# A change to a kernel

A Trainium2 kernel in Tile for eight cores. Each change is traced through the code before it is run; then its result is given, and at the end why.

## The inputs

From the reference program:

~~~python
D_MODEL = 1024
BATCH = 1
SEQ = 512
DEPTH = 1
HEAD_DIM = 64
D_MIX = D_MODEL
D_MIX_A = D_MIX // 2
D_MIX_B = D_MIX - D_MIX_A
N_HEADS_A = D_MIX_A // HEAD_DIM
DIFF_QK_DIM = HEAD_DIM // 2
N_HEADS_B = D_MIX_B // HEAD_DIM
GQA_GROUP = 4
N_KV_B = N_HEADS_B // GQA_GROUP
D_FF = ((8 * D_MODEL // 3 + 127) // 128) * 128
GRID_W = 64
ROPE_THETA = 10000.0
ROPE_AXIS_DIM = HEAD_DIM // 2
N_BUCKETS = 32
MAX_DISTANCE = 128
Q_BLOCK = 128
EPS = 1e-6
COLS_QA = N_HEADS_A * 2 * DIFF_QK_DIM
COLS_KA = N_HEADS_A * 2 * DIFF_QK_DIM
COLS_VA = N_HEADS_A * HEAD_DIM
COLS_QB = N_HEADS_B * HEAD_DIM
COLS_KB = N_KV_B * HEAD_DIM
COLS_VB = N_KV_B * HEAD_DIM
D_IN_PROJ = COLS_QA + COLS_KA + COLS_VA + COLS_QB + COLS_KB + COLS_VB
kernel_name = "hybrid_diffattn_gqa_axialrope_macaron"
_first_inputs = setup_float32
_narrow_inputs = setup_float32
~~~

The reference program's inputs, by name, type and shape, before any split over the cores:

~~~text
x: bfloat16 [1, 512, 1024]
ffn1_norm: bfloat16 [1, 1024]
ffn1_w_gate: bfloat16 [1, 1024, 2816]
ffn1_w_up: bfloat16 [1, 1024, 2816]
ffn1_w_down: bfloat16 [1, 2816, 1024]
mix_norm: bfloat16 [1, 1024]
w_in: bfloat16 [1, 1024, 2304]
lambda_q1: bfloat16 [1, 32]
lambda_k1: bfloat16 [1, 32]
lambda_q2: bfloat16 [1, 32]
lambda_k2: bfloat16 [1, 32]
diff_subln: bfloat16 [1, 64]
q_norm: bfloat16 [1, 64]
k_norm: bfloat16 [1, 64]
rel_bias: bfloat16 [32, 8]
w_out: bfloat16 [1, 1024, 1024]
ffn2_norm: bfloat16 [1, 1024]
ffn2_w_gate: bfloat16 [1, 1024, 2816]
ffn2_w_up: bfloat16 [1, 1024, 2816]
ffn2_w_down: bfloat16 [1, 2816, 1024]
final_norm: bfloat16 [1024]
~~~

## The kernel

This version passes the check below. Parts that the changes do not touch are left out, as marked.

~~~python
import math
from contextlib import ExitStack
import numpy as np
import ml_dtypes
import concourse.bass as bass
from concourse import mybir
F32 = mybir.dt.float32
BF = mybir.dt.bfloat16
HF = mybir.dt.float16
AF = mybir.ActivationFunctionType
OP = mybir.AluOpType
AX = mybir.AxisListType
# ... lines 13 to 24 left out
def _consts():
    bf, hf = ml_dtypes.bfloat16, np.float16
    c = {}
    ident = np.eye(128)
    blk = np.zeros((128, 128))
    blk[:64, :64] = 1
    blk[64:, 64:] = 1
    sel2 = np.zeros((128, 4, 128))
    for R in range(8):
        for q in range(16):
            for h in range(4):
                sel2[R * 16 + q, h, (R // 4) * 64 + q * 4 + h] = 1
    c["cb"] = np.concatenate([blk, ident[::-1]], axis=1).astype(bf)
    c["cs"] = sel2.reshape(128, 512).astype(bf)
    rot = np.zeros((128, 128))
    for i in range(0, 128, 2):
        rot[i + 1, i] = -1.0
        rot[i, i + 1] = 1.0
    pos = np.arange(512)
    inv = 10000.0 ** (-np.arange(0, 32, 2, dtype=np.float32) / 32)
    ang = np.concatenate([(pos // 64)[:, None] * inv, (pos % 64)[:, None] * inv], axis=1)
    ang = np.repeat(ang, 2, axis=1).T
    sel1 = np.zeros((128, 32))
    for R in range(8):
        for q in range(16):
# ... lines 50 to 56 stand in the diff
    large = np.minimum(large, 15)
    bk = np.where(rel > 0, 16, 0) + np.where(n < 8, n, large)
    c["coh"] = (bk[None, :] == np.arange(32)[:, None]).astype(bf)
    c["cpair"] = np.kron(np.eye(32), np.ones((4, 4))).astype(np.float32)
    return c
def kernel(tc, ins, outs):
    with tc.manual_schedule():
        _body(tc, ins, outs)
def _emit_scheduled(ops, free, lat=0.2):
    by = {o["name"]: o for o in ops}
    users = {n: [] for n in by}
    for o in ops:
        for d in o["deps"]:
            users[d].append(o["name"])
    prio = {}
    def rank(n):
        if n not in prio:
            prio[n] = by[n]["dur"] + max((rank(u) + lat for u in users[n]), default=0.0)
        return prio[n]
    for n in by:
        rank(n)
    for n in by:
        prio[n] += by[n]["boost"]
    free = dict(free)
    eng_free, end, left, order, pend = {}, {}, set(by), [], []
    now = 0.0
    while left:
        for t, tag in [p for p in pend if p[0] <= now + 1e-9]:
            free[tag] += 1
            pend.remove((t, tag))
        started = False
        for n in sorted(left, key=lambda n: (-prio[n], n)):
            o = by[n]
            if eng_free.get(o["eng"], 0.0) > now + 1e-9:
                continue
            if any(d not in end or end[d] + (lat if by[d]["eng"] != o["eng"] else 0.05) > now + 1e-9 for d in o["deps"]):
                continue
            if any(free[a] < 1 for a in o["alloc"]):
                continue
            for a in o["alloc"]:
                free[a] -= 1
            end[n] = now + o["dur"]
            eng_free[o["eng"]] = end[n]
            for a in o["free"]:
                pend.append((end[n] + lat, a))
            order.append(n)
            left.remove(n)
# ... lines 104 to 109 stand in the diff
    nc = tc.nc
    out = outs[0]
    V, A, T, G, SP = nc.vector, nc.scalar, nc.tensor, nc.gpsimd, nc.sync
    cst = _consts()
    with ExitStack() as es:
        wp = es.enter_context(tc.sbuf_pool(name="wp", bufs=1))
        sb = es.enter_context(tc.sbuf_pool(name="sb", bufs=1))
        wk = es.enter_context(tc.sbuf_pool(name="wk", bufs=4))
        ps = es.enter_context(tc.psum_pool(name="ps", bufs=1))
        def bank(shape, dtype=F32, name="bank"):
            return ps.tile(shape, dtype, tag="bank", bufs=6, name=name)
        def aux(shape, dtype=F32, name="aux"):
            return ps.tile(shape, dtype, tag="aux", bufs=2, name=name)
# ... lines 123 to 125 left out
        def const(name, dt, eng, after=None):
            arr = cst[name]
            d = nc.inline_tensor(arr, name=name)
            tl = sb.tile(list(arr.shape), dt, name=name)
            i = eng.dma_start(out=tl[:], in_=d[:])
            if after is not None:
                sync_dep(i, after)
            return tl
        A.preload_act_table_set("natural_log_exp_and_others")
        wz = sb.tile([128, 512], BF, name="wz")
        V.memset(wz[:], 0.0)
        grow = sb.tile([24, 128], BF, name="grow")
        G.dma_start(out=grow[0:8, :], in_=ins["ffn1_norm"][0].rearrange("(c p) -> c p", p=128))
        ident = sb.tile([128, 128], BF, name="ident")
        G.memset(ident[:], 0.0)
        G.affine_select(out=ident[:], in_=ident[:], compare_op=OP.not_equal, fill=1.0, base=0,
                        pattern=[[-1, 128]], channel_multiplier=1)
        rb = sb.tile([32, 1], BF, name="rb")
        G.dma_start(out=rb[:], in_=ins["rel_bias"][:, :])
        coh = const("coh", BF, G)
        G.dma_start(out=grow[8:16, :], in_=ins["mix_norm"][0].rearrange("(c p) -> c p", p=128))
        G.dma_start(out=grow[16:24, :], in_=ins["ffn2_norm"][0].rearrange("(c p) -> c p", p=128))
        xt = [sb.tile([128, 1024], BF, name=f"x{t}") for t in range(2)]
        SP.dma_start(out=xt[0][:], in_=ins["x"][0, 0:128, :])
        SP.dma_start(out=xt[1][:], in_=ins["x"][0, 128:256, :])
        wgu1 = wp.tile([128, 8, 1408], BF, name="wgu1", tag="wgu")
        def load_gu(dst, wg, wu, groups, first=None):
            for lo, hi in groups:
                r = slice(lo * 128, hi * 128)
                q = [SP.dma_start(out=dst[:, lo:hi, 0:704], in_=wg[0, r, :].rearrange("(c p) f -> p c f", p=128)),
                     SP.dma_start(out=dst[:, lo:hi, 768:1408], in_=wu[0, r, 0:640].rearrange("(c p) f -> p c f", p=128))]
                if hi == 8:
                    q.append(SP.dma_start(out=dst[:, :, 704:768], in_=wu[0, :, 640:704].rearrange("(c p) f -> p c f", p=128)))
# ... lines 159 to 161 left out
        def load_d(dst, wd):
            SP.dma_start(out=dst[:, 0:5, :], in_=wd[0, 0:640, :].rearrange("(b p) d -> p b d", p=128))
            SP.dma_start(out=dst[64:128, 5, :], in_=wd[0, 640:704, :])
        load_gu(wgu1, ins["ffn1_w_gate"], ins["ffn1_w_up"], ((0, 1), (1, 2), (2, 4), (4, 6), (6, 8)))
        ones = sb.tile([128, 128], BF, name="ones")
        G.memset(ones[:], 1.0)
        wd1 = wp.tile([128, 6, 1024], BF, name="wd1")
        G.memset(wd1[0:64, 5, :], 0.0)
        load_d(wd1, ins["ffn1_w_down"])
        sel1 = const("csel", HF, SP)[:]
        pid = SP.partition_id()
        kvo = SP.snap((pid // 4) * 64)
        ho = SP.snap(pid * 64)
        wi = wp.tile([128, 8, 384], BF, name="wi")
        w_in = ins["w_in"][0]
        for k, off in enumerate([ho, 512 + ho, 1536 + ho, 2048 + kvo, 1024 + ho, 2176 + kvo]):
            SP.dma_start(out=wi[:, :, k * 64:(k + 1) * 64],
                         in_=w_in[:, bass.ds(off, 64)].rearrange("(c p) f -> p c f", p=128))
        epst = sb.tile([128, 2], F32, name="epst")
        G.memset(epst[:, 0:1], EPS)
        G.memset(epst[:, 1:2], EPS / 16)
        ones32 = sb.tile([128, 128], F32, name="ones32")
        G.memset(ones32[:], 1.0)
        e0 = sb.tile([128, 1], F32, name="e0")
        G.memset(e0[:], 1.0 / 128)
        gsf = sb.tile([128, 1], F32, name="gsf")
        G.memset(gsf[64:128], 1.0)
        wd2 = wp.tile([128, 6, 1024], BF, name="wd2")
        G.memset(wd2[0:64, 5, :], 0.0)
        hT = sb.tile([128, 6, 256], HF, name="hT")
        G.memset(hT[0:64, 5, :], 0.0)
        h2 = sb.tile([128, 6, 256], BF, name="h2")
        G.memset(h2[0:64, 5, :], 0.0)
        lamv = sb.tile([128, 4, 32], BF, name="lamv")
        for k, nm in enumerate(["lambda_q1", "lambda_k1", "lambda_q2", "lambda_k2"]):
            G.dma_start(out=lamv[:, k, :], in_=ins[nm][0:1, :].broadcast_to([128, 32]))
        gqk = sb.tile([128, 1], BF, name="gqk")
        G.dma_start(out=gqk[0:64], in_=ins["q_norm"][0].rearrange("(p o) -> p o", o=1))
        G.dma_start(out=gqk[64:128], in_=ins["k_norm"][0].rearrange("(p o) -> p o", o=1))
        gsl = sb.tile([128, 1], BF, name="gsl")
        G.dma_start(out=gsl[0:64], in_=ins["diff_subln"][0].rearrange("(p o) -> p o", o=1))
# ... lines 203 to 212 stand in the diff
        def warm(n, name):
            pw = bank([128, 512], name=name)
            for _ in range(n):
                T.matmul(pw[:], lhsT=wz[:, 0:128], rhs=wz[:], start=True, stop=True, skip_group_check=True)
        warm(6, "pw0")
        ss0 = sb.tile([128, 2], F32, name="ss0")
        junk = sb.tile([128, 1024], BF, name="junk", tag="junk0")
        junkv = sb.tile([128, 1024], BF, name="junkv", tag="junk1")
        A.activation(out=junk[:], in_=xt[0][:], func=AF.Square, accum_out=ss0[:, 0:1])
        xnT = sb.tile([128, 8, 256], HF, name="xnT")
        gT = sb.tile([128, 3, 8], F32, name="gT")
        pT = [bank([128, 4, 256], BF, name=f"pT{k}") for k in range(2)]
        for c in range(8):
            T.transpose(pT[c // 4][:, c % 4, 0:128], xt[0][:, c * 128:(c + 1) * 128], ident[:])
        pg = aux([128, 8], BF, name="pg")
        T.transpose(pg[:], grow[0:8, :], ident[0:8, 0:8])
        g1f = sb.tile([128, 8], F32, name="g1f")
        V.tensor_scalar(out=g1f[:], in0=pg[:], scalar1=1.0 / 16, scalar2=None, op0=OP.mult)
        for c in range(8):
            T.transpose(pT[c // 4][:, c % 4, 128:256], xt[1][:, c * 128:(c + 1) * 128], ident[:])
        for c in range(8):
            if c >= 4:
                A.activation(out=xnT[:, c, :], in_=pT[c // 4][:, c % 4, :], func=AF.Copy, scale=g1f[:, c:c + 1])
            else:
                V.tensor_scalar(out=xnT[:, c, :], in0=pT[c // 4][:, c % 4, :], scalar1=g1f[:, c:c + 1], scalar2=None, op0=OP.mult)
        V.tensor_tensor_reduce(out=junkv[:], in0=xt[1][:], in1=xt[1][:], scale=1.0, scalar=0.0,
                               op0=OP.mult, op1=OP.add, accum_out=ss0[:, 1:2])
        r0 = sb.tile([128, 2], F32, name="r0")
        lnexp(r0[:], ss0[:], 1.0 / 1024)
        A.preload_act_table_set("silu_and_others")
        r16 = sb.tile([128, 2], F32, name="r16")
        V.tensor_scalar(out=r16[:], in0=r0[:], scalar1=16.0, scalar2=None, op0=OP.mult)
        dg = sb.tile([128, 2, 128], F32, name="dg")
        for t in range(2):
            V.tensor_scalar(out=dg[:, t, :], in0=ident[:], scalar1=r16[:, t:t + 1], scalar2=None, op0=OP.mult)
        r128 = sb.tile([128, 2], F32, name="r128")
        V.tensor_scalar(out=r128[:], in0=r0[:], scalar1=128.0, scalar2=None, op0=OP.mult)
        def gu(acc, w, rhs, b, c):
            o = acc[b][:] if b < 5 else acc[b][:]
            if b < 5:
                T.matmul(o[:, 0:256], lhsT=w[:, c, b * 128:(b + 1) * 128], rhs=rhs(c),
                         start=(c == 0), stop=(c == 7), skip_group_check=True)
                T.matmul(o[:, 256:512], lhsT=w[:, c, 768 + b * 128:896 + b * 128], rhs=rhs(c),
                         start=False, stop=(c == 7), skip_group_check=True)
            else:
                T.matmul(o[:, 0:256], lhsT=w[:, c, 640:768], rhs=rhs(c),
                         start=(c == 0), stop=(c == 7), skip_group_check=True)
        def finish(acc, b, rbt, ht, hs):
            lo = 0 if b < 5 else 64
            n = 128 if b < 5 else 64
            tg = wk.tile([128, 256], F32, name="tg", tag="e0")
            V.tensor_tensor(out=tg[lo:128], in0=acc[b][0:n, 0:256], in1=rbt[0:n, :], op=OP.mult)
            s = wk.tile([128, 256], F32, name="sg", tag="e1")
            A.activation(out=s[lo:128], in_=tg[lo:128], func=AF.Silu)
            def second():
                u = acc[b][:, 256:512] if b < 5 else acc[b][64:128, 0:256]
                V.scalar_tensor_tensor(out=ht[lo:128, b, :], in0=s[lo:128], scalar=hs, in1=u, op0=OP.mult, op1=OP.mult)
            return second
        def swiglu(w, rhs, rbt, ht, hs, KO, M, mid):
            acc = [bank([128, 512], name=f"acc{b}") for b in range(6)]
            for c in range(KO):
                for b in range(5):
                    gu(acc, w, rhs, b, c)
                if c == M - 1:
                    mid()
            prev = None
            for b in range(6):
                for c in range(KO if b < 5 else 0, 8):
                    gu(acc, w, rhs, b, c)
                nxt = finish(acc, b, rbt, ht, hs)
                if prev is not None:
                    prev()
                prev = nxt
            prev()
        rb1 = sb.tile([128, 256], F32, name="rb1")
        gmx = sb.tile([128, 8, 1], F32, name="gmx")
        bvec = sb.tile([1, 1024], BF, name="bvec")
# ... lines 290 to 296 stand in the diff
            V.tensor_scalar(out=gmx[:, :, 0], in0=gT[:, 1, :], scalar1=1.0 / 16, scalar2=None, op0=OP.mult)
            prb = aux([128, 256], name="prb")
# ... lines 299 to 304 stand in the diff
                T.matmul(pbs[k][:], lhsT=rb[:], rhs=coh[:, k * 512:(k + 1) * 512], start=True, stop=True)
                A.activation(out=bvec[:, k * 512:(k + 1) * 512], in_=pbs[k][:], func=AF.Copy)
            SP.dma_start(out=bdram[:].rearrange("(o f) -> o f", o=1), in_=bvec[:])
            SP.dma_start(out=bw[:], in_=bass.AP(bdram, 0, [[1, 128], [1, 896]]))
        swiglu(wgu1, lambda c: xnT[:, c, :], rb1, hT, 0.25, 6, 3, mid1)
        A.preload_act_table_set("natural_log_exp_and_others")
        part1 = [[sb.tile([128, 512], HF, name=f"part1_{t}{d}", tag=f"part{t}{d}") for d in range(2)] for t in range(2)]
        rc1 = [[sb.tile([128, 512], HF, name=f"rc1_{t}{d}") for d in range(2)] for t in range(2)]
        hall = [[sb.tile([128, 8, 128], HF, name=f"hall{t}{k}") for k in range(2)] for t in range(2)]
        rall = [sb.tile([128, 8, 32], HF, name=f"rall{t}") for t in range(2)]
        oall = sb.tile([128, 8, 64], BF, name="oall")
# ... lines 316 to 328 left out
        x1p = [bank([128, 8, 2, 16], name=f"x1p{t}") for t in range(2)]
        x1v = [x1p[t][:].rearrange("p c a q -> p c (a q)") for t in range(2)]
        hnT = sb.tile([128, 2, 8, 32], HF, name="hnT")
        sq1 = sb.tile([128, 2, 8, 32], BF, name="sq1")
        x1s = sb.tile([128, 8, 64], F32, name="x1s")
        r1 = sb.tile([128, 2, 32], HF, name="r1")
        r1f = sb.tile([128, 2, 32], F32, name="r1f")
        rnat = sb.tile([128, 512], HF, name="rnat")
        bt = sb.tile([128, 896], F32, name="bt")
        gate = []
        def down1(t, d, bs, pd):
            for b in bs:
                T.matmul(pd[:], lhsT=hT[:, b, t * 128:(t + 1) * 128], rhs=wd1[:, b, d * 512:(d + 1) * 512],
                         start=(b == 0), stop=(b == 5))
        def share1(t, d, pd):
            V.scalar_tensor_tensor(out=part1[t][d][:], in0=pd[:], scalar=r128[:, t:t + 1],
                                   in1=xt[t][:, d * 512:(d + 1) * 512], op0=OP.mult, op1=OP.add)
            send(rc1[t][d], part1[t][d][:], rearrange="R (S q) f -> S (R q) f")
        def gather_x1(t):
            for c in range(8):
                T.matmul(x1p[t][:, c, :, :], lhsT=rc1[t][c // 4][:, (c % 4) * 128:(c % 4 + 1) * 128], rhs=sel1, start=True, stop=True, skip_group_check=True)
            for k in range(2):
                ck = slice(4 * k, 4 * k + 4)
                V.tensor_tensor(out=hnT[:, t, ck], in0=x1v[t][:, ck], in1=gmx[:, ck].broadcast_to([128, 4, 32]), op=OP.mult)
                send(hall[t][k], hnT[:, t, ck].rearrange("p c f -> p (c f)"), repeat="R p f -> S p R f")
            A.activation(out=sq1[:, t], in_=x1v[t], func=AF.Square, scale=1.0 / 16)
        def norm_x1(t):
            pss = aux([128, 32], name="pss1")
            for c in range(8):
                gate.append(T.matmul(pss[:], lhsT=ones, rhs=sq1[:, t, c, :], start=(c == 0), stop=(c == 7)))
            A.activation(out=r1f[:, t], in_=pss[:], func=AF.Ln, bias=epst[:, 1:2], scale=1.0 / 1024)
            A.activation(out=r1[:, t], in_=r1f[:, t], func=AF.Exp, scale=-0.5)
            send(rall[t], r1[:, t], repeat="R p f -> S p R f")
            for a in range(2):
                A.activation(out=x1s[:, :, (2 * a + t) * 16:(2 * a + t + 1) * 16], in_=x1v[t][:, :, a * 16:(a + 1) * 16], func=AF.Copy, scale=0.25)
        def nat_r(t):
            for a in range(2):
                V.tensor_copy(out=rnat[:, (2 * a + t) * 128:(2 * a + t + 1) * 128].rearrange("p (r i) -> p r i", r=8),
                              in_=rall[t][:].rearrange("p r (a i) -> p a r i", a=2)[:, a])
        def proj(p, k, t):
            po = p[:].rearrange("p (a t r i) -> p t a r i", a=2, t=2, r=8)[:, t]
            for c in range(8):
                T.matmul(po, lhsT=wi[:, c, k * 128:(k + 1) * 128],
                         rhs=hall[t][c // 4][:].rearrange("p r (c a i) -> p c a r i", a=2, i=16)[:, c % 4],
                         start=(c == 0), stop=(c == 7), skip_group_check=True)
        for t, d in ((0, 0), (0, 1), (1, 0)):
            pd = bank([128, 512], name="pd1")
            down1(t, d, range(6), pd)
            share1(t, d, pd)
        for h in range(2):
            hs = slice(512 + h * 256, 768 + h * 256)
            pd = bank([128, 256], name="pd1h")
            for b in range(6):
                T.matmul(pd[:], lhsT=hT[:, b, 128:256], rhs=wd1[:, b, hs], start=(b == 0), stop=(b == 5))
            V.scalar_tensor_tensor(out=part1[1][1][:, h * 256:(h + 1) * 256], in0=pd[:], scalar=r128[:, 1:2],
                                   in1=xt[1][:, hs], op0=OP.mult, op1=OP.add)
            if h == 0:
                gather_x1(0)
        send(rc1[1][1], part1[1][1][:], rearrange="R (S q) f -> S (R q) f")
        norm_x1(0)
        lsum = sb.tile([128, 2], F32, name="lsum")
        ljunk = sb.tile([128, 32], F32, name="ljunk")
        for k in range(2):
            V.tensor_tensor_reduce(out=ljunk[:], in0=lamv[:, 2 * k, :], in1=lamv[:, 2 * k + 1, :], scale=1.0, scalar=0.0,
                                   op0=OP.mult, op1=OP.add, accum_out=lsum[:, k:k + 1])
        lexp = sb.tile([128, 2], F32, name="lexp")
        A.activation(out=lexp[:], in_=lsum[:], func=AF.Exp)
# ... lines 396 to 403 stand in the diff
        pB = bank([128, 512], name="pB")
        proj(pA, 0, 0)
        gather_x1(1)
# ... lines 407 to 421 stand in the diff
            sync_dep(i, gate[-1])
        wgu2 = wp.tile([128, 8, 1408], BF, name="wgu2", tag="wgu")
        load_gu(wgu2, ins["ffn2_w_gate"], ins["ffn2_w_up"], ((0, 2), (2, 4), (4, 6), (6, 8)), gate[-1])
        x2z = sb.tile([128, 8, 2, 32, 4], BF, name="x2z")
# ... lines 426 to 451 stand in the diff
            def deco(f):
# ... lines 453 to 628 stand in the diff
        xs = [sb.tile([128, 2, 4, 4, 32], BF, name=f"xs{k}", tag=f"junk{k}") for k in range(2)]
        x2 = sb.tile([128, 8, 64], F32, name="x2")
        sq2 = sb.tile([128, 8, 64], BF, name="sq2")
        for k in range(2):
            for c0 in (4 * k, 4 * k + 2):
              for c in (c0, c0 + 1):
                for r in range(8):
                    gate.append(T.matmul(pYs[c // 2][:, c % 2, :], lhsT=wo[:, r, c * 128:(c + 1) * 128], rhs=oall[:, r, :],
                             start=(r == 0), stop=(r == 7), skip_group_check=True))
                if c == 0:
                    sync_dep(SP.dma_start(out=wd2[:, 0:2, :], in_=ins["ffn2_w_down"][0, 0:256, :].rearrange("(b p) d -> p b d", p=128)), gate[-8])
              for c in (c0, c0 + 1):
                V.scalar_tensor_tensor(out=xs[k][:, :, 0, c % 4, :], in0=pYs[c // 2][:, c % 2, :].rearrange("p (a t) -> p a t", a=2), scalar=gT[:, 2, c:c + 1],
                                       in1=x1g[:, c, :].rearrange("p (a t) -> p a t", a=2), op0=OP.mult, op1=OP.add)
            A.activation(out=xs[k][:, :, 3, :, :], in_=xs[k][:, :, 0, :, :], func=AF.Copy)
            for j in (1, 2):
                V.tensor_copy(out=xs[k][:, :, j, :, :], in_=xs[k][:, :, 0, :, :])
            send(xall[k], xs[k][:].rearrange("p a j c t -> p (a j) (c t)"), rearrange="R p S f -> S p R f")
            ck = slice(4 * k, 4 * k + 4)
            for m in (2 * k, 2 * k + 1):
                V.tensor_tensor(out=x2[:, 2 * m:2 * m + 2, :], in0=pYs[m][:], in1=x1s[:, 2 * m:2 * m + 2, :], op=OP.add)
            A.activation(out=sq2[:, ck, :], in_=x2[:, ck, :], func=AF.Square)
        for t in range(2):
            for a in range(2):
                for h in range(4):
                    G.tensor_copy(out=x2z[:, 2 * h:2 * h + 2, t, a * 16:(a + 1) * 16, h], in_=x2[:, 2 * h:2 * h + 2, (2 * a + t) * 16:(2 * a + t + 1) * 16])
# ... lines 655 to 660 left out
        def mid2():
            pss = aux([128, 64], name="pss2")
            for c in range(8):
                i = T.matmul(pss[:], lhsT=ones, rhs=sq2[:, c, :], start=(c == 0), stop=(c == 7))
            q = [SP.dma_start(out=wd2[64:128, 5, :], in_=ins["ffn2_w_down"][0, 640:704, :]),
                 SP.dma_start(out=wd2[:, 2:5, :], in_=ins["ffn2_w_down"][0, 256:640, :].rearrange("(b p) d -> p b d", p=128)),
                 SP.dma_start(out=gf[:], in_=bass.AP(ins["final_norm"], 0, [[0, 32], [256, 4], [1, 256]]))]
            late.extend([const("cs", BF, SP)[:], const("cpair", F32, SP)])
# ... lines 669 to 671 left out
            lnexp(r2[:], pss[:], 1.0 / 1024)
            A.preload_act_table_set("silu_and_others")
            rs2 = sb.tile([128, 2, 4, 32], F32, name="rs2")
            for j in range(4):
                (V if j % 2 else G).tensor_copy(out=rs2[:, :, j, :], in_=r2[:].rearrange("p (a t) -> p a t", a=2))
            send(rall2, rs2[:].rearrange("p a j t -> p (a j) t"), rearrange="R p S f -> S p R f")
# ... lines 678 to 684 left out
        V.tensor_scalar(out=rcol[:], in0=prc[:], scalar1=0.5, scalar2=None, op0=OP.mult)
# ... lines 686 to 734 left out
~~~

## The check

Each version is built for the chip and then run in the instruction-level simulator with its race detector on. The run must end, and the outputs must be finite and agree with the reference within bounds. A version can fail by a data race, a semaphore race, a deadlock, NaN or inf, wrong values, a read of memory that it has not written, or a refusal by the build. The simulator fills memory that was never written with NaN and refuses most reads of bytes that still belong to an earlier tile. Tile gives a tile its slot at its first write; tiles of one tag take their slots in the order in which the code first writes them, while other ready work may be reordered; a deadlock over slots is found when the kernel is built.

## Change 1, to the kernel above

~~~diff
--- before.py
+++ after.py
@@ -50,7 +50,7 @@
             sel1[R * 16 + q, (R // 4) * 16 + q] = 1
     c["csel"] = sel1.astype(hf)
     c["cf"] = np.concatenate([rot, np.concatenate([np.cos(ang)] * 2), np.concatenate([np.sin(ang)] * 2)], axis=1).astype(hf)
-    rel = np.arange(1024) - 511
+    rel = 511 - np.arange(1024)
     n = np.abs(rel)
     nf = np.maximum(n, 1).astype(np.float32)
     large = 8 + (np.log(nf / np.float32(8)) / np.float32(math.log(16)) * np.float32(8)).astype(np.int32)
@@ -104,6 +104,7 @@
             started = True
         if not started:
             now += 0.01
+            assert now < 100, sorted(left)
     for n in order:
         by[n]["f"]()
 def _body(tc, ins, outs):
@@ -203,10 +204,21 @@
         gf = sb.tile([128, 256], BF, name="gf")
         cb = const("cb", BF, SP)
         blk, flip = cb[:, 0:128], cb[:, 128:256]
+        cf = const("cf", HF, SP)
+        rot, cos, sin = cf[:, 0:128], cf[:, 128:640], cf[:, 640:1152]
+        kz = [sb.tile([128, 512], HF, name=f"kz{m}") for m in range(3)]
+        for m in range(3):
+            G.memset(kz[m][:], 0.0)
+        vb = sb.tile([128, 4, 2, 65], BF, name="vb")
+        G.memset(vb[:], 1.0)
+        e0h = sb.tile([128, 1], HF, name="e0h")
+        G.memset(e0h[:], 1.0 / 128)
         gqf = sb.tile([128, 1], F32, name="gqf")
         G.tensor_scalar(out=gqf[0:64], in0=gqk[0:64], scalar1=0.125, scalar2=None, op0=OP.mult)
         G.tensor_scalar(out=gqf[64:128], in0=gqk[64:128], scalar1=1.0, scalar2=None, op0=OP.mult)
         G.tensor_scalar(out=gsf[0:64], in0=gsl[0:64], scalar1=0.8, scalar2=None, op0=OP.mult)
+        rotg = sb.tile([128, 128], HF, name="rotg")
+        cosg = sb.tile([128, 512], HF, name="cosg")
         def lnexp(outt, ss, scale, eps=0):
             A.activation(out=outt, in_=ss, func=AF.Ln, bias=epst[0:ss.shape[0], eps:eps + 1], scale=scale)
             A.activation(out=outt, in_=outt, func=AF.Exp, scale=-0.5)
@@ -290,7 +302,6 @@
         bdram = nc.dram_tensor("bias_vec", [1024], BF)
         bw = sb.tile([128, 896], BF, name="bw")
         def mid1():
-            bias_vec()
             pg = aux([128, 24], BF, name="pg")
             T.transpose(pg[:], grow[:], ident[0:24, 0:24])
             V.tensor_copy(out=gT[:].rearrange("p k c -> p (k c)"), in_=pg[:])
@@ -299,6 +310,7 @@
             for t in range(2):
                 T.matmul(prb[:, t * 128:(t + 1) * 128], lhsT=ones32[:], rhs=dg[:, t, :], start=True, stop=True, skip_group_check=True)
             V.tensor_copy(out=rb1[:], in_=prb[:])
+            bias_vec()
         def bias_vec():
             pbs = [aux([1, 512], name="pb") for k in range(2)]
             for k in range(2):
@@ -396,8 +408,8 @@
         nlam = sb.tile([128, 1], F32, name="nlam")
         V.tensor_tensor(out=nlam[:], in0=lexp[:, 1:2], in1=lexp[:, 0:1], op=OP.subtract)
         V.tensor_scalar(out=nlam[:], in0=nlam[:], scalar1=-0.2, scalar2=None, op0=OP.add)
-        Dl = sb.tile([128, 128], F32, name="Dl")
-        V.tensor_scalar(out=Dl[:], in0=ident[:], scalar1=nlam[:], scalar2=None, op0=OP.mult)
+        G.tensor_scalar(out=rotg[:], in0=rot, scalar1=gqf[:], scalar2=None, op0=OP.mult)
+        G.tensor_scalar(out=cosg[:], in0=cos, scalar1=gqf[:], scalar2=None, op0=OP.mult)
         warm(2, "pw1")
         pA = bank([128, 512], name="pA")
         pV = bank([128, 512], name="pV")
@@ -407,15 +419,15 @@
         proj(pB, 1, 0)
         norm_x1(1)
         nat_r(0)
-        for lo, hi in ((0, 512), (512, 896)):
+        for lo, hi in ((0, 4), (4, 7)):
             pb = aux([128, 512], name="pbt")
-            T.matmul(pb[:, 0:hi - lo], lhsT=flip, rhs=bw[:, lo:hi], start=True, stop=True)
-            A.activation(out=bt[:, lo:hi], in_=pb[:, 0:hi - lo], func=AF.Copy)
+            for j in range(lo, hi):
+                T.matmul(pb[:, (j - lo) * 128:(j - lo + 1) * 128], lhsT=bw[:, 768 - 128 * j:896 - 128 * j], rhs=flip,
+                         start=True, stop=True, skip_group_check=True)
+            A.activation(out=bt[:, lo * 128:hi * 128], in_=pb[:, 0:(hi - lo) * 128], func=AF.Copy)
         proj(pV, 2, 0)
         nat_r(1)
         proj(pA, 0, 1)
-        cf = const("cf", HF, SP, gate[-1])
-        rot, cos, sin = cf[:, 0:128], cf[:, 128:640], cf[:, 640:1152]
         wo = wp.tile([128, 8, 1024], BF, name="wo")
         for lo in (0, 64):
             i = SP.dma_start(out=wo[lo:lo + 64], in_=ins["w_out"][0, lo * 8:lo * 8 + 512, :].rearrange("(r p) d -> p r d", p=64))
@@ -426,26 +438,26 @@
         G.memset(x2z[:], 0.0)
         x1g = sb.tile([128, 8, 64], F32, name="x1g")
         qk = sb.tile([128, 512], HF, name="qk")
-        kT = sb.tile([64, 512], HF, name="kT")
-        qr = sb.tile([128, 512], F32, name="qr")
+        qr = sb.tile([128, 512], HF, name="qr")
         sqB = sb.tile([128, 512], BF, name="sqB")
+        rcv = sb.tile([128, 4], F32, name="rcv")
         vT = sb.tile([128, 512], BF, name="vT")
-        vb = sb.tile([128, 4, 128], BF, name="vb")
-        rB = sb.tile([128, 512], F32, name="rB")
-        qn = sb.tile([128, 512], HF, name="qn")
+        rB = sb.tile([128, 512], HF, name="rB")
+        rBf = sb.tile([128, 512], F32, name="rBf", tag="junk0")
         t1 = sb.tile([128, 512], HF, name="t1")
         t2 = sb.tile([128, 512], HF, name="t2")
+        t3 = sb.tile([128, 512], HF, name="t3")
         qkB = sb.tile([128, 512], HF, name="qkB")
-        kBT = sb.tile([64, 512], HF, name="kBT")
-        z = sb.tile([128, 4, 3], F32, name="z")
         rz = sb.tile([128, 4, 3], F32, name="rz")
+        c2 = sb.tile([128, 4], F32, name="c2")
         nm = sb.tile([128, 4, 3], F32, name="nm")
         oA = sb.tile([128, 4, 64], F32, name="oA")
+        o1 = sb.tile([128, 4, 64], F32, name="o1")
         osb = sb.tile([128, 4, 128], BF, name="osb")
         osend = sb.tile([128, 8, 4, 16], BF, name="osend")
-        sqA = sb.tile([128, 4, 64], F32, name="sqA")
+        sqA = sb.tile([128, 64], BF, name="sqA")
         ssA = sb.tile([128, 4], F32, name="ssA")
-        rA = sb.tile([128, 4, 1], F32, name="rA")
+        rA = sb.tile([128, 4], F32, name="rA")
         st = {}
         ops = []
         def op(name, eng, dur, deps, alloc=(), free=(), boost=0):
@@ -453,176 +465,186 @@
                 ops.append(dict(name=name, eng=eng, dur=dur, deps=deps, alloc=alloc, free=free, f=f, boost=boost))
                 return f
             return deco
-        @op("pV", "PE", 1.05, [], boost=3)
+        @op("pB", "PE", 1.05, [], boost=7)
+        def _():
+            proj(pB, 1, 1)
+        @op("pV", "PE", 1.05, ["pB"], boost=0)
         def _():
             proj(pV, 2, 1)
-        @op("pB", "PE", 1.05, [], boost=7)
-        def _():
-            proj(pB, 1, 1)
-        @op("qk", "V", 0.6, [], free=("bank",))
-        def _():
-            V.scalar_tensor_tensor(out=qk[:], in0=pA[:], scalar=32 ** -0.25, in1=rnat[:], op0=OP.mult, op1=OP.mult)
-        @op("kT", "V", 0.2, ["qk"])
-        def _():
-            V.tensor_copy(out=kT[:], in_=qk[64:128, :])
-        @op("vT", "V", 0.6, ["pV"], free=("bank",), boost=5)
-        def _():
-            V.tensor_tensor(out=vT[:], in0=pV[:], in1=rnat[:], op=OP.mult)
-        @op("qr", "V", 0.6, ["pB"], free=("bank",), boost=7)
-        def _():
-            V.tensor_tensor(out=qr[:], in0=pB[:], in1=rnat[:], op=OP.mult)
-        @op("sqB", "A", 0.52, ["qr"], boost=7)
-        def _():
-            A.activation(out=sqB[:], in_=qr[:], func=AF.Square)
-        @op("pvt", "PE", 0.3, ["vT"], alloc=("aux",), boost=5)
+        @op("prcv", "PE", 0.15, [], alloc=("aux",))
+        def _():
+            st["prcv"] = aux([128, 4], name="prcv")
+            for g in range(4):
+                T.matmul(st["prcv"][:, g:g + 1], lhsT=rnat[:, g * 128:(g + 1) * 128], rhs=e0h[:], start=True, stop=True, skip_group_check=True)
+        @op("rcv", "V", 0.07, ["prcv"], free=("aux",))
+        def _():
+            V.tensor_copy(out=rcv[:], in_=st["prcv"][:])
+        @op("vT", "A", 0.5, ["pV"], free=("bank",), boost=7)
+        def _():
+            A.activation(out=vT[:], in_=pV[:], func=AF.Copy)
+        @op("pvt", "PE", 0.25, ["vT"], alloc=("aux",))
         def _():
             st["pvt"] = aux([128, 4, 128], BF, name="pvt")
             for g in range(4):
                 T.transpose(st["pvt"][:, g, :], vT[:, g * 128:(g + 1) * 128], ident[:])
-        @op("vb", "A", 0.48, ["pvt"], free=("aux",), boost=5)
-        def _():
-            A.activation(out=vb[:], in_=st["pvt"][:], func=AF.Copy)
+        @op("vb", "A", 0.9, ["pvt", "rcv"], free=("aux",))
+        def _():
+            for g in range(4):
+                A.activation(out=vb[:, g, :, 0:64], in_=st["pvt"][:, g, :].rearrange("p (h v) -> p h v", h=2), func=AF.Copy, scale=rcv[:, g:g + 1])
+        @op("qk", "V", 0.6, [], free=("bank",), boost=20)
+        def _():
+            V.scalar_tensor_tensor(out=qk[:], in0=pA[:], scalar=32 ** -0.25, in1=rnat[:], op0=OP.mult, op1=OP.mult)
+        @op("kz0", "V", 0.2, ["qk"], boost=20)
+        def _():
+            V.tensor_copy(out=kz[0][0:32, :], in_=qk[64:96, :])
+        @op("kz1", "A", 0.5, ["qk"], boost=20)
+        def _():
+            A.activation(out=kz[1][32:64, :], in_=qk[96:128, :], func=AF.Copy)
+        @op("qr", "V", 0.6, ["pB"], free=("bank",), boost=7)
+        def _():
+            V.tensor_tensor(out=qr[:], in0=pB[:], in1=rnat[:], op=OP.mult)
+        @op("sqB", "A", 0.52, ["qr"], boost=7)
+        def _():
+            A.activation(out=sqB[:], in_=qr[:], func=AF.Square)
+        @op("t1", "G", 0.7, ["qr"], boost=7)
+        def _():
+            G.tensor_tensor(out=t1[:], in0=qr[:], in1=cosg[:], op=OP.mult)
+        @op("prot", "PE", 0.27, ["qr"], alloc=("bank",), boost=7)
+        def _():
+            st["prot"] = bank([128, 512], name="prot")
+            T.matmul(st["prot"][:], lhsT=rotg[:], rhs=qr[:], start=True, stop=True)
+        @op("t2", "V", 0.6, ["prot"], free=("bank",), boost=5)
+        def _():
+            V.tensor_tensor(out=t2[:], in0=st["prot"][:], in1=sin, op=OP.mult)
+        @op("t3", "G", 0.7, ["t1", "t2"], boost=7)
+        def _():
+            G.tensor_tensor(out=t3[:], in0=t1[:], in1=t2[:], op=OP.add)
         @op("pssB", "PE", 0.27, ["sqB"], alloc=("bank",), boost=7)
         def _():
             st["pssB"] = bank([128, 512], name="pssB")
             T.matmul(st["pssB"][:], lhsT=blk, rhs=sqB[:], start=True, stop=True)
-        @op("rB", "A", 1.1, ["pssB"], free=("bank",), boost=7)
-        def _():
-            lnexp(rB[:], st["pssB"][:], 1.0 / 64)
-        @op("qn", "V", 0.66, ["rB"], boost=7)
-        def _():
-            V.scalar_tensor_tensor(out=qn[:], in0=qr[:], scalar=gqf[:], in1=rB[:], op0=OP.mult, op1=OP.mult)
-        @op("prot", "PE", 0.27, ["qn"], alloc=("bank",), boost=7)
-        def _():
-            st["prot"] = bank([128, 512], name="prot")
-            T.matmul(st["prot"][:], lhsT=rot, rhs=qn[:], start=True, stop=True)
-        @op("t1", "V", 0.335, ["qn"], boost=7)
-        def _():
-            V.tensor_tensor(out=t1[:], in0=qn[:], in1=cos, op=OP.mult)
-        @op("t2", "V", 0.6, ["prot"], free=("bank",), boost=7)
-        def _():
-            V.tensor_tensor(out=t2[:], in0=st["prot"][:], in1=sin, op=OP.mult)
-        @op("qkB", "V", 0.335, ["t1", "t2"], boost=7)
-        def _():
-            V.tensor_tensor(out=qkB[:], in0=t1[:], in1=t2[:], op=OP.add)
+        @op("rB", "A", 1.1, ["pssB"], free=("bank",), boost=5)
+        def _():
+            A.activation(out=rBf[:], in_=st["pssB"][:], func=AF.Ln, bias=epst[:, 0:1], scale=1.0 / 64)
+            A.activation(out=rB[:], in_=rBf[:], func=AF.Exp, scale=-0.5)
+        @op("qkB", "V", 0.335, ["t3", "rB"], boost=7)
+        def _():
+            V.tensor_tensor(out=qkB[:], in0=t3[:], in1=rB[:], op=OP.mult)
         @op("kBT", "V", 0.2, ["qkB"], boost=7)
         def _():
-            V.tensor_copy(out=kBT[:], in_=qkB[64:128, :])
-        @op("x1g", "G", 3.3, ["sqA"])
+            V.tensor_copy(out=kz[2][0:64, :], in_=qkB[64:128, :])
+        @op("x1g", "G", 3.3, ["t3"])
         def _():
             for c in range(8):
                 G.tensor_scalar(out=x1g[:, c, :], in0=x1s[:, c, :], scalar1=gT[:, 2, c:c + 1], scalar2=None, op0=OP.mult)
+        def av(pO, eT, kb0, h):
+            for kb in range(4):
+                T.matmul(pO, lhsT=eT[:, kb, :], rhs=vb[:, kb, h, :], start=(kb == 0), stop=(kb == 3), skip_group_check=True)
         for g in range(4):
             sl = slice(g * 128, (g + 1) * 128)
-            for m in (1, 0):
-                @op(f"S{g}{m}", "PE", 0.4, ["kT"], alloc=("bank",), boost=2.0 * (3 - g))
+            bA, bB = 2.0 * (3 - g) + 3, 1.0 * (3 - g)
+            for m in (0, 1):
+                @op(f"S{g}{m}", "PE", 0.27, [f"kz{m}"], alloc=("bank",), boost=bA)
                 def _(g=g, m=m, sl=sl):
                     pS = bank([128, 512], name="pS")
-                    T.matmul(pS[:], lhsT=qk[32 * m:32 * m + 32, sl], rhs=kT[32 * m:32 * m + 32, :], start=True, stop=True)
+                    T.matmul(pS[:], lhsT=qk[:, sl], rhs=kz[m][:], start=True, stop=True)
                     st["S", g, m] = pS
-                @op(f"M{g}{m}", "V", 0.61, [f"S{g}{m}"], alloc=("sb",), free=("bank",), boost=2.0 * (3 - g))
+                @op(f"M{g}{m}", "V", 0.61, [f"S{g}{m}"], alloc=("sb",), free=("bank",), boost=bA)
                 def _(g=g, m=m):
                     sbias = wk.tile([128, 512], F32, name="sbias")
                     V.tensor_tensor_reduce(out=sbias[:], in0=st["S", g, m][:], in1=bt[:, 384 - 128 * g:896 - 128 * g], scale=-1.0, scalar=3.0e38,
                                            op0=OP.add, op1=OP.min, accum_out=nm[:, g, m:m + 1])
                     st["b", g, m] = sbias
-                @op(f"E{g}{m}", "A", 0.71, [f"M{g}{m}"], alloc=(f"e{m}",), free=("sb",), boost=2.0 * (3 - g))
+                @op(f"E{g}{m}", "A", 0.53, [f"M{g}{m}"], alloc=(f"e{m}",), free=("sb",), boost=bA)
                 def _(g=g, m=m):
                     e = wk.tile([128, 512], BF, tag=f"e{m}", name="e")
-                    A.activation(out=e[:], in_=st["b", g, m][:], func=AF.Exp, scale=-1.0, bias=nm[:, g, m:m + 1], accum_out=z[:, g, m:m + 1])
+                    A.activation(out=e[:], in_=st["b", g, m][:], func=AF.Exp, scale=-1.0, bias=nm[:, g, m:m + 1])
                     st["e", g, m] = e
-            @op(f"W{g}", "V", 0.1, [f"E{g}1"], boost=2.0 * (3 - g))
-            def _(g=g):
-                V.reciprocal(out=rz[:, g, 1:2], in_=z[:, g, 1:2])
-            @op(f"R{g}", "V", 0.08, [f"E{g}0"], boost=2.0 * (3 - g))
-            def _(g=g):
-                V.reciprocal(out=rz[:, g, 0:1], in_=z[:, g, 0:1])
-            @op(f"D{g}", "V", 0.16, [f"E{g}0", f"W{g}"], alloc=("D",), boost=2.0 * (3 - g))
-            def _(g=g):
-                D = wk.tile([128, 128], BF, name="D")
-                V.tensor_scalar(out=D[:], in0=Dl[:], scalar1=z[:, g, 0:1], scalar2=rz[:, g, 1:2], op0=OP.mult, op1=OP.mult)
-                st["D", g] = D
-            @op(f"TA{g}", "PE", 0.8, [f"D{g}"], alloc=("aux",), free=("e0", "e1", "D"), boost=2.0 * (3 - g))
-            def _(g=g):
-                pE = aux([128, 4, 128], name="pE")
-                for kb in range(4):
-                    ks = slice(kb * 128, (kb + 1) * 128)
-                    T.matmul(pE[:, kb, :], lhsT=st["e", g, 0][:, ks], rhs=ident[:], start=True, stop=False, skip_group_check=True)
-                    T.matmul(pE[:, kb, :], lhsT=st["e", g, 1][:, ks], rhs=st["D", g][:], start=False, stop=True, skip_group_check=True)
-                st["TA", g] = pE
-            @op(f"XA{g}", "A", 0.48, [f"TA{g}"], alloc=("eT",), free=("aux",), boost=2.0 * (3 - g))
-            def _(g=g):
-                eT = wk.tile([128, 4, 128], BF, tag="eT", name="eT")
-                A.activation(out=eT[:], in_=st["TA", g][:], func=AF.Copy)
-                st["XA", g] = eT
-            @op(f"AA{g}", "PE", 0.4, [f"XA{g}", "vb"], alloc=("bank",), free=("eT",), boost=2.0 * (3 - g))
-            def _(g=g):
-                st["AA", g] = av(st["XA", g], 0)
-            @op(f"OA{g}", "A", 0.16, [f"AA{g}", f"R{g}"], free=("bank",), boost=2.0 * (3 - g))
-            def _(g=g):
-                A.activation(out=oA[:, g, :], in_=st["AA", g][:, 0:64], func=AF.Copy, scale=rz[:, g, 0:1])
-            @op(f"SB{g}", "PE", 0.27, ["kBT"], alloc=("bank",), boost=1.0 * (3 - g))
+                @op(f"TA{g}{m}", "PE", 0.25, [f"E{g}{m}"], alloc=("aux",), free=(f"e{m}",), boost=bA)
+                def _(g=g, m=m):
+                    pE = aux([128, 4, 128], BF, name="pE")
+                    for kb in range(4):
+                        T.transpose(pE[:, kb, :], st["e", g, m][:, kb * 128:(kb + 1) * 128], ident[:])
+                    st["TA", g, m] = pE
+                @op(f"XA{g}{m}", "A" if m else "V", 0.48 if m else 0.33, [f"TA{g}{m}"], alloc=(f"eT{m}",), free=("aux",), boost=bA)
+                def _(g=g, m=m):
+                    eT = wk.tile([128, 4, 128], BF, tag=f"eT{m}", name="eT")
+                    if m:
+                        A.activation(out=eT[:], in_=st["TA", g, m][:], func=AF.Copy)
+                    else:
+                        V.tensor_copy(out=eT[:], in_=st["TA", g, m][:])
+                    st["XA", g, m] = eT
+            @op(f"AA{g}", "PE", 0.35, [f"XA{g}0", f"XA{g}1", "vb"], alloc=("bank",), free=("eT0", "eT1"), boost=bA)
+            def _(g=g):
+                pO = bank([128, 2, 65], name="pO")
+                for m in range(2):
+                    av(pO[:, m, :], st["XA", g, m], 0, 0)
+                st["AA", g] = pO
+            @op(f"RA{g}", "V", 0.15, [f"AA{g}"], boost=bA)
+            def _(g=g):
+                V.reciprocal(out=rz[:, g, 0:2], in_=st["AA", g][:, :, 64])
+                V.tensor_scalar(out=c2[:, g:g + 1], in0=rz[:, g, 1:2], scalar1=nlam[:], scalar2=None, op0=OP.mult)
+            @op(f"O1{g}", "A", 0.16, [f"RA{g}"], boost=bA)
+            def _(g=g):
+                A.activation(out=o1[:, g, :], in_=st["AA", g][:, 0, 0:64], func=AF.Copy, scale=rz[:, g, 0:1])
+            @op(f"OA{g}", "V", 0.16, [f"O1{g}"], free=("bank",), boost=bA)
+            def _(g=g):
+                V.scalar_tensor_tensor(out=oA[:, g, :], in0=st["AA", g][:, 1, 0:64], scalar=c2[:, g:g + 1], in1=o1[:, g, :], op0=OP.mult, op1=OP.add)
+            @op(f"QA{g}", "A", 0.3, [f"OA{g}"], boost=bA)
+            def _(g=g):
+                A.activation(out=sqA[:], in_=oA[:, g, :], func=AF.Square, accum_out=ssA[:, g:g + 1])
+            if g % 2:
+                @op(f"rA{g}", "A", 0.2, [f"QA{g}", f"QA{g - 1}"], boost=bA)
+                def _(g=g):
+                    lnexp(rA[:, g - 1:g + 1], ssA[:, g - 1:g + 1], 1.0 / 64)
+            @op(f"nA{g}", "G", 0.25, [f"rA{g | 1}"], boost=bA)
+            def _(g=g):
+                G.tensor_scalar(out=osb[:, g, 0:64], in0=oA[:, g, :], scalar1=rA[:, g:g + 1], scalar2=None, op0=OP.mult)
+            @op(f"SB{g}", "PE", 0.27, ["kBT"], alloc=("bank",), boost=bB)
             def _(g=g, sl=sl):
                 pS = bank([128, 512], name="pS")
-                T.matmul(pS[:], lhsT=wz[:, 0:128], rhs=wz[:], start=True, stop=True, skip_group_check=True)
-                T.matmul(pS[:], lhsT=qkB[0:64, sl], rhs=kBT[:], start=True, stop=True)
+                T.matmul(pS[:], lhsT=qkB[:, sl], rhs=kz[2][:], start=True, stop=True)
                 st["SB", g] = pS
-            @op(f"MB{g}", "V", 0.6, [f"SB{g}"], boost=1.0 * (3 - g))
+            @op(f"MB{g}", "V", 0.6, [f"SB{g}"], free=("bank",), boost=bB)
             def _(g=g):
                 V.tensor_reduce(out=nm[:, g, 2:3], in_=st["SB", g][:], axis=AX.X, op=OP.max, negate=True)
-            @op(f"EB{g}", "A", 0.67, [f"MB{g}"], free=("bank",), boost=1.0 * (3 - g))
-            def _(g=g):
-                e = wk.tile([128, 512], BF, tag="e2", name="e")
-                A.activation(out=e[:], in_=st["SB", g][:], func=AF.Exp, bias=nm[:, g, 2:3], accum_out=z[:, g, 2:3])
-                st["e", g, 2] = e
-            @op(f"RB{g}", "V", 0.08, [f"EB{g}"], boost=1.0 * (3 - g))
-            def _(g=g):
-                V.reciprocal(out=rz[:, g, 2:3], in_=z[:, g, 2:3])
-            @op(f"TB{g}", "PE", 0.27, [f"EB{g}"], alloc=("aux",), boost=1.0 * (3 - g))
-            def _(g=g):
-                pE = aux([128, 4, 128], BF, name="pEb")
+            @op(f"DB{g}", "G", 0.3, [f"MB{g}"], alloc=("D",), boost=bB)
+            def _(g=g):
+                D = wk.tile([128, 1, 128], BF, name="D")
+                G.tensor_scalar(out=D[:, 0, :], in0=ident[:], scalar1=nm[:, g, 2:3], scalar2=None, op0=OP.mult)
+                st["D", g] = D
+            @op(f"TB{g}", "PE", 0.5, [f"DB{g}"], alloc=("bank",), free=("D",), boost=bB)
+            def _(g=g, sl=sl):
+                pE = bank([128, 4, 128], name="pEb")
                 for kb in range(4):
-                    T.transpose(pE[:, kb, :], st["e", g, 2][:, kb * 128:(kb + 1) * 128], ident[:])
+                    T.matmul(pE[:, kb, :], lhsT=kz[2][:, kb * 128:(kb + 1) * 128], rhs=qkB[:, sl], start=(kb == 0), stop=False, skip_group_check=True)
+                T.matmul(pE[:], lhsT=ones[:], rhs=st["D", g][:].broadcast_to([128, 4, 128]), start=False, stop=True, skip_group_check=True)
                 st["TB", g] = pE
-            @op(f"XB{g}", "V", 0.33, [f"TB{g}"], alloc=("eT",), free=("aux",), boost=1.0 * (3 - g))
-            def _(g=g):
-                eT = wk.tile([128, 4, 128], BF, tag="eT", name="eT")
-                V.tensor_copy(out=eT[:], in_=st["TB", g][:])
+            @op(f"EB{g}", "A", 0.5, [f"TB{g}"], alloc=("eT2",), free=("bank",), boost=bB)
+            def _(g=g):
+                eT = wk.tile([128, 4, 128], BF, tag="eT2", name="eT")
+                A.activation(out=eT[:], in_=st["TB", g][:], func=AF.Exp)
                 st["XB", g] = eT
-            @op(f"AB{g}", "PE", 0.4, [f"XB{g}", "vb"], alloc=("bank",), free=("eT",), boost=1.0 * (3 - g))
-            def _(g=g):
-                st["AB", g] = av(st["XB", g], 64)
-            @op(f"OB{g}", "A", 0.16, [f"AB{g}", f"RB{g}"], free=("bank",), boost=1.0 * (3 - g))
+            @op(f"AB{g}", "PE", 0.2, [f"EB{g}", "vb"], alloc=("bank",), free=("eT2",), boost=bB)
+            def _(g=g):
+                pO = bank([128, 65], name="pO")
+                av(pO[:], st["XB", g], 0, 1)
+                st["AB", g] = pO
+            @op(f"RB{g}", "V", 0.08, [f"AB{g}"], boost=bB)
+            def _(g=g):
+                V.reciprocal(out=rz[:, g, 2:3], in_=st["AB", g][:, 64:65])
+            @op(f"OB{g}", "A", 0.16, [f"RB{g}"], free=("bank",), boost=bB)
             def _(g=g):
                 A.activation(out=osb[:, g, 64:128], in_=st["AB", g][:, 0:64], func=AF.Copy, scale=rz[:, g, 2:3])
-            @op(f"OT{g}", "PE", 0.1, ["nA", f"OB{g}"], alloc=("aux",), boost=1.0 * (3 - g))
+            @op(f"OT{g}", "PE", 0.1, [f"nA{g}", f"OB{g}"], alloc=("aux",), boost=bB)
             def _(g=g):
                 pOT = aux([128, 128], BF, name="pOT")
                 T.transpose(pOT[:], osb[:, g, :], ident[:])
                 st["OT", g] = pOT
-            @op(f"OX{g}", "V", 0.2, [f"OT{g}"], free=("aux",), boost=1.0 * (3 - g))
+            @op(f"OX{g}", "V", 0.2, [f"OT{g}"], free=("aux",), boost=bB)
             def _(g=g):
                 V.tensor_scalar(out=osend[:, :, g, :], in0=st["OT", g][:].rearrange("p (s i) -> p s i", s=8), scalar1=gsf[:], scalar2=None, op0=OP.mult)
-        def av(eT, vo):
-            pO = bank([128, 512], name="pO")
-            if vo:
-                T.matmul(pO[:, 64:512], lhsT=wz[:, 0:128], rhs=wz[:, 0:448], start=True, stop=True, skip_group_check=True)
-            for kb in range(4):
-                T.matmul(pO[:, 0:64], lhsT=eT[:, kb, :], rhs=vb[:, kb, vo:vo + 64], start=(kb == 0), stop=(kb == 3), skip_group_check=True)
-            return pO
-        @op("sqA", "G", 0.68, [f"OA{g}" for g in range(4)])
-        def _():
-            G.tensor_tensor(out=sqA[:], in0=oA[:], in1=oA[:], op=OP.mult)
-        @op("ssA", "V", 0.335, ["sqA"])
-        def _():
-            V.tensor_reduce(out=ssA[:], in_=sqA[:], axis=AX.X, op=OP.add)
-        @op("rA", "A", 0.43, ["ssA"])
-        def _():
-            lnexp(rA[:, :, 0], ssA[:], 1.0 / 64)
-        @op("nA", "V", 0.335, ["rA"])
-        def _():
-            V.tensor_tensor(out=osb[:, :, 0:64], in0=oA[:], in1=rA[:].broadcast_to([128, 4, 64]), op=OP.mult)
-        _emit_scheduled(ops, {"bank": 3, "aux": 2, "sb": 4, "e0": 4, "e1": 4, "D": 4, "eT": 4})
+        _emit_scheduled(ops, {"bank": 3, "aux": 2, "sb": 4, "e0": 4, "e1": 4, "D": 4, "eT0": 4, "eT1": 4, "eT2": 4})
         send(oall, osend[:].rearrange("p s g i -> p s (g i)"), rearrange="R p S f -> S p R f")
         warm(4, "pw3")
         pYs = [bank([128, 2, 64], name=f"pY{k}") for k in range(4)]
~~~

### Trace

1. Hunks in order.
   - `rel` is reversed, which alters `coh`.
   - An `assert now < 100` is added to the emitter.
   - `cf` is loaded early. `kz[0..2]`, `vb` (now `[128,4,2,65]`), `e0h`, `rotg` and `cosg` are new or moved.
   - `bias_vec()` moves to the end of `mid1` (tag `aux`).
   - `Dl` goes; `rotg` and `cosg` are computed on GpSimd.
   - `pbt` becomes seven 128-column matmuls.
   - The tile list changes: `rBf` takes tag `junk0`, and `t3`, `o1`, `c2`, `rcv` appear.
   - The op list is rewritten (tags `bank`, `aux`, `sb`, `e0/e1`, `D`, `eT0..2`).

2. Does the reversed `rel` still give the same `bt`? Before: `bt[p,f] = bvec[127-p+f]`, with rel = f-384-p. Now `lhsT=bw[:, 768-128*j:896-128*j]`, `rhs=flip` gives out[p,n] = bw[127-n, 768-128j+p] = bvec[895-n-128j+p]. With rel = 511-i that is (128j+n)-384-p. For j=0, n=0, p=0 it is -384; for j=6, n=127, p=0 it is 511. The two agree. The largest index is 127+768+127=1022, inside 1024; for j=6 the slice is `bw[:, 0:128]`. The second trip covers j=4..6, or 384 columns, written to `bt[:, 512:896]`. Each matmul has `start=True`, which clears bits in the bank and not data, and no column is accumulated into later. Closed.

3. `mid1`: the order on `aux` is now `pg`, `prb`, then two `pb`. `pg` ends with the copy to `gT` and `prb` with `V.tensor_copy(out=rb1[:]...)`, both issued before `bias_vec()`. Two slots suffice. `bias_vec` is a name of the enclosing body, bound before `swiglu` runs `mid1`. `bw` is read much later, after its DMA. No cycle arises.

4. `rotg` and `cosg`: `cf` is written by the SP DMA in `const`, now with no `after`; `gqf` is written by two GpSimd ops covering 0:64 and 64:128. `prot = rotg.T @ qr` contracts over the partition carrying the gain, so it equals rot applied to gain·qr. `t1 = qr*cosg` carries the same gain. `rB` is constant over each 64-row half (through `blk`), and `rot` pairs neighbours within a half, so multiplying by `rB` last in `qkB` is the same formula. `qr` in fp16 holds normalised projections, of order one; no overflow is seen. All GpSimd operands (`qr`, `cosg`, `t1`, `t2`) are in SBUF; `t2` reads PSUM on VectorE.

5. Zero-padded keys: `kz[0][0:32]` comes from `qk[64:96]`, `kz[1][32:64]` from `qk[96:128]`, `kz[2][0:64]` from `qkB[64:128]`; every other row is the GpSimd memset 0. `lhsT=qk[:, sl]` spans 128 rows, but rows outside the map meet zeros and are finite. Starts are 0, 32, 64, 96. `S{g}{m}` waits for `kz{m}`, which waits for `qk`. The result equals the old 32-row product.

6. Values: `vT` is now an unscaled copy. Does `rcv` restore the token scale? `nat_r` fills `rnat` from `r1`, identical on every partition because `pss` comes from an all-ones product. `prcv[:,g] = rnat[:, g-block].T @ e0h` with `e0h`=1/128, so each token receives its own factor on its partition, which is the partition of `pvt` after the transpose. `vb[:, g, :, 0:64]` is overwritten, and column 64 keeps the memset 1, giving the denominator. h=0 is the A half and h=1 the B half, as before.

7. AA: `pO` `[128,2,65]` fp32 is 520 bytes in one bank. m=0 runs kb 0..3 with start on kb=0; then m=1 kb=0 starts. Does that clear spoil m=0? The Trainium skill's PSUM page says `first_mm` clears bits and not data, and the m=0 group has ended. `RA` reads columns 64, `O1` scales by 1/z0, and `OA` adds AA1·(nlam/z1). This is the old combination. `RA` (V), `O1` (A) and `OA` (V) touch one bank, yet `O1` consumes `rz` and `OA` consumes `o1`, so data dependencies chain them.

8. TB is the riskiest: four matmuls with `start=(kb == 0)` in one bank, then `ones` times the broadcast `D` with `start=False`. kb=0 clears the 2 KiB bank's bits on all quadrants. kb=1..3 (columns 128..511) find bits clear and overwrite. The last one finds every bit set and adds. out[k,q] receives sum_p D[p,q] = nm[q], the negated maximum, on every k. The bf16 rounding of `D` is common to numerator and column-64 denominator, so it cancels. `[128,1,128]` broadcast to `[128,4,128]` matches `pE`'s 512 columns. `EB` then needs no bias. Closed by the bit rule.

9. Slots: are the emitter's counts balanced?
   - `bank`: qk, qr and vT free the three held; prot/t2, pssB/rB, S/M, AA/OA, SB/MB, TB/EB, AB/OB pair.
   - `aux`: prcv/rcv, pvt/vb, TA/XA, OT/OX pair. `vb` waits on `rcv` while holding one aux, but the other aux holders (`TA`) end in `XA`, which needs only `eT` slots: four for four g.
   - `D` DB/TB, `eT2` EB/AB, `e0/e1` E/TA, `sb` M/E.

   An alloc is emitted only after the freeing op has ended, so each reuse follows its release in program order. `nA0` waits on `rA1`, which exists because `users` is built after all ops. Summed durations stay far below 100, so the assert is quiet.

10. `junk0`: `junk` is 1024×2 = 2048 B, `rBf` 512×4 = 2048 B, `xs[0]` 1024×2 = 2048 B. First writes run in code order: the early Square, `rB`, then `xs`. `rBf`'s only reader is the Exp in the same op, long before `xs`. No stall results.

11. `QA` writes a shared bf16 `sqA` with fp32 accumulator `ssA`, the same form as `junk` with `ss0`; all writes are on ScalarE and nothing reads it. `rA` pairs g-1 and g by `lnexp`, with `Ln` and `Exp` in the active set. `nA` (GpSimd) and `OB` write disjoint halves of `osb` before `OT`.

12. Space: additions (three `kz` 3072, `cosg`, `t3`, `o1` 1024 each, `eT0..2` 12288) against removals (`eT`, `e2` 8192, `kT`, `kBT`, `qn` 3072, narrowed `qr`, `rB` and others) leave about 4 KiB of growth per partition. The full total cannot be formed from the printed lines; the weights take about 68 KiB.

13. No fault was found. The riskiest new access is the bank-wide accumulation in `TB`, closed by `start=(kb == 0)` before the `start=False` matmuls; next is the `rel`/`flip` index, closed by arithmetic. Remaining doubt lies in fp16 rounding and unseen lines. The forecast is a pass.

Verdict before the run: it passes the check (chance of passing: 86 in 100).

### Result

The version passed the check.

## Why change 1 passed

A near version produced NaN or inf:

~~~text
concourse.bass_interp.WorkerFailure: Worker process crashed during simulation: 1 (exit code 1), 2 (exit code 1), 3 (exit code 1), 4 (exit code 1), 5 (exit code 1), 6 (exit code 1), 7 (exit code 1), 8 (exit code 1)
Worker 1 raised bass_rust.NonfiniteError: rz_642 has 100 nonfinite elements, 78.125%
(The other workers' errors are in this exception's `raised`, and on stderr.)
~~~

From that version to this one:

~~~diff
--- before.py
+++ after.py
@@ -618,5 +618,5 @@
                 pE = bank([128, 4, 128], name="pEb")
                 for kb in range(4):
-                    T.matmul(pE[:, kb, :], lhsT=kz[2][:, kb * 128:(kb + 1) * 128], rhs=qkB[:, sl], start=True, stop=False, skip_group_check=True)
+                    T.matmul(pE[:, kb, :], lhsT=kz[2][:, kb * 128:(kb + 1) * 128], rhs=qkB[:, sl], start=(kb == 0), stop=False, skip_group_check=True)
                 T.matmul(pE[:], lhsT=ones[:], rhs=st["D", g][:].broadcast_to([128, 4, 128]), start=False, stop=True, skip_group_check=True)
                 st["TB", g] = pE
~~~

The bias by the negated maximum now enters through TensorE. In `TB`, four `T.matmul(pE[:, kb, :], ...)` fill one bank (4 × 128 fp32 columns, 2 KiB), and a closing matmul with `rhs=st["D", g][:].broadcast_to([128, 4, 128])` adds `nm`. The Trainium skill's PSUM page gives the rule: `first_mm` clears the written-bits of the whole bank on the quadrants written, leaves the data, and a later matmul without it adds where a bit is set and overwrites where it is clear. With `start=(kb == 0)` only the first clears; kb 1 to 3 overwrite their clear columns and set bits, so the closing matmul finds all 512 set and adds.

In the near version, every kb clears. After kb 3 only columns 384 to 511 are set, so the closing matmul replaces the scores in columns 0 to 383 by `nm`. `EB` then gives exp(-max) for three key blocks of four. The message names `rz`; likely the column written by `RB`: where the true maximum lies in a lost block and scores are large, every exponential underflows, the denominator is 0 and `V.reciprocal` gives inf. 100 of 128 rows is near the three quarters expected. The score size is not printed, so that last link is likely, not shown.

On a chip. No chip run of this version is shown, and a pass in the simulator leaves that open.

The trace in hindsight. Step 8 decided it: "kb=1..3 (columns 128..511) find bits clear and overwrite. The last one finds every bit set and adds", which is what the near version lacks. The space count in step 12 recounts to 18738 bytes added against 14768 removed, before padding, so "about 4 KiB" holds. Step 4's "of order one" for `qr` was a guess, since the input scale is not printed; the pass settles that fp16 suffices for the checked inputs in the simulator. The pass also settles the slot balance of step 9 and the space left open in step 12.

To carry over. When several matmuls write separate columns of one PSUM bank on the same quadrants and a later matmul with `start=False` must add to all of them, check that none after the first sets `start`. A later `start` clears the earlier columns' bits and the addition becomes an overwrite.
